# A change to a kernel

A Trainium2 kernel in raw Bass. Each change is traced through the code before it is run; then its result is given, and at the end why.

## The inputs

From the reference program:

~~~python
D_MODEL = 2048
BATCH = 1
SEQ = 256
DEPTH = 2
HEAD_DIM = 128
N_HEADS = D_MODEL // HEAD_DIM
A_Q_HEADS = N_HEADS // 2
A_KV_HEADS = A_Q_HEADS // 4
A_HALF_WINDOW = 128
B_HEADS = N_HEADS - A_Q_HEADS
B_CONFIGS = ((128, 1), (512, 4), (2048, 16))
C_HEADS = N_HEADS
GRID_W = 64
NA_KH = 8
NA_KW = 16
RMS_EPS = 1e-5
NEG = -1e30
A_Q_COLS = A_Q_HEADS * HEAD_DIM
A_KV_COLS = A_KV_HEADS * HEAD_DIM
B_COLS = B_HEADS * HEAD_DIM
AB_WIDTH = A_Q_COLS + B_COLS
AB_SPLITS = (A_Q_COLS,
             A_Q_COLS + A_KV_COLS,
             A_Q_COLS + 2 * A_KV_COLS,
             A_Q_COLS + 2 * A_KV_COLS + B_COLS,
             A_Q_COLS + 2 * A_KV_COLS + 2 * B_COLS,
             A_Q_COLS + 2 * A_KV_COLS + 3 * B_COLS)
AB_IN_COLS = A_Q_COLS + 2 * A_KV_COLS + 3 * B_COLS + AB_WIDTH
C_WIDTH = C_HEADS * HEAD_DIM
C_IN_COLS = 4 * C_WIDTH
DEPTH_2 = 1
POOL_WINDOWS = (2, 4, 8, 16)
POOL_GROUPS = 4
POOL_GROUP_DIM = D_MODEL // 16
GDN_HEAD_DIM = 128
GDN_CONV = 4
def setup_inputs(seed=0):
    out = dict(first_inputs(seed))
    for name, value in second_inputs(seed + 1).items():
        if name != "x":
            out[name + "_2"] = value
    return out
def setup_inputs(seed=0):
    import zlib
    import numpy as np
    out = dict(_drawn_inputs(seed))
    spreads = {}
    factors = {'ln_ab': 7.675,
     'sink_a': 4.877,
     'ln_c': 8.0,
     'rpb_c': 4.262,
     'norm1_w_2': 3.823,
     'pool_b_2': 64.0,
     'gdn_norm_w_2': 23.605,
     'lru_conv_b_2': 10.573,
     'lru_ba_2': 200.0,
     'lru_bx_2': 198.16,
     'norm2_w_2': 12.386,
     'final_norm_w_2': 22.687,
     'pool_scale_2': 7.782}
    for name, (base, spread) in spreads.items():
        noise = np.random.default_rng([zlib.crc32(name.encode()), seed]).standard_normal(out[name].shape)
        drawn = base * np.exp(spread * noise) if base else spread * noise
        out[name] = __import__('jax').numpy.asarray(drawn.astype(out[name].dtype))
    for name, factor in factors.items():
        out[name] = (out[name] * factor).astype(out[name].dtype)
    return out
~~~

## The kernel

This version passes the check below. Parts that the changes do not touch are left out, as marked.

~~~python
from contextlib import ExitStack
import concourse.bass as bass
from concourse import mybir
F32, FR = mybir.dt.float32, mybir.dt.float32r
ALU, ACT, AX_X = mybir.AluOpType, mybir.ActivationFunctionType, mybir.AxisListType.X
P = 128
S = 256
D = 2048
NT = S // P
NK = D // P
PANEL = 512
QK = 4
# ... lines 13 to 20 left out
GDN_H = 6
LRU_B = 6
POOL_G = 4
FFN_GROUPS = 3
N_AB, N_OUT, N_C, N_IN2, N_FFN = 13, 4, 16, 10, 12
AT_AB = 0
AT_OUT_AB = AT_AB + N_AB
AT_C = AT_OUT_AB + N_OUT
AT_OUT_C = AT_C + N_C
AT_IN2 = AT_OUT_C + N_OUT
AT_OUT2 = AT_IN2 + N_IN2
# ... lines 32 to 35 left out
AB_PANELS = ((0, 0), (AB_KV, 16), (512, 4), (AB_BQ, 8), (AB_BK, 20), (AB_BV, 24),
# ... lines 37 to 41 left out
AB_BY_TOKEN, C_BY_TOKEN = (5, 8), (2, 5, 8, 11)
# ... lines 43 to 47 left out
U0, Q0, K0, V0, Z0, XR0, GR0, CONV0, SPARE0 = 0, 4, 10, 16, 22, 28, 34, 40, 58
SQ0 = CONV0 + 6
PR_LN_AB, PR_LN_C, PR_N1, PR_N2 = 0, 16, 32, 48
# ... lines 51 to 56 left out
M_LEVEL, M_NAT, M_T, M_LE, M_GT, M_ONES, M_POOLW = 0, 7, 8, 9, 10, 11, 12
class Chain:
    def __init__(self, eng, sem):
        self.eng, self.sem, self.n = eng, sem, 0
# ... lines 61 to 68 left out
def program(nc, a):
    ctx = ExitStack()
    with ctx:
        def sb(name, shape, dt=F32):
            return ctx.enter_context(nc.sbuf_tensor(name, shape, dt))
        def sem(name):
            return ctx.enter_context(nc.semaphore(name))
        resid = sb("resid", [P, NT, D])
        act_x = sb("act_x", [P, NK, 2, S], FR)
        act_hi, act_lo = act_x[:, :, 0, :], act_x[:, :, 1, :]
        raw = sb("raw", [P, 4, QK, PANEL])
        w_hi = sb("w_hi", [P, 2, QK, PANEL], FR)
        w_lo = sb("w_lo", [P, 2, QK, PANEL], FR)
        work = sb("work", [P, 28, S])
        ident = sb("ident", [P, P])
# ... lines 84 to 92 left out
        with nc.sbuf_tensor("proj", [P, 64, S], F32) as proj:
# ... lines 94 to 97 left out
        acc = ctx.enter_context(nc.psum_tensor("acc", [P, 2, 2 * PANEL], F32))
        aux = ctx.enter_context(nc.psum_tensor("aux", [P, 4, PANEL], F32))
# ... lines 100 to 106 stand in the diff
        low_copied, summed, evacuated = sem("low_copied"), sem("summed"), sem("evacuated")
        resid_normed = sem("resid_normed")
        squares, squares_of_f, x_f_ready = (sem(n) for n in ("squares", "squares_of_f", "x_f_ready"))
# ... lines 110 to 139 left out
        level_open, level_first, level_masked, by_vector, x_init, x_turned, x_copied, x_next, w1_ready, w1_out, z_ready_inv = (
            sem(n) for n in ("level_open", "level_first", "level_masked", "by_vector", "x_init", "x_turned", "x_copied",
                             "x_next", "w1_ready", "w1_out", "z_ready_inv"))
        x_back_mm, x_back = sem("x_back_mm"), sem("x_back")
# ... lines 144 to 150 stand in the diff
            sem(n) for n in ("ff_conv", "ff_gelu", "ff_scaled", "ff_val", "ff_split", "final_landed"))
        T = lambda b: work[:, 2 * b:2 * b + 2, :]
# ... lines 153 to 191 left out
        wide = lambda v: v.rearrange("p k n -> p (k n)").rearrange("p (k n) -> p k n", n=S)
# ... lines 193 to 198 left out
        tiles = lambda first, n: proj[:, first:first + n, :]
        blocks = lambda first, n: proj[:, first:first + n // 2, :].rearrange("p a (b s) -> p (a b) s", b=2)
        wblocks = lambda first, n: work[:, first:first + n // 2, :].rearrange("p a (b s) -> p (a b) s", b=2)
        consts = wblocks(20, 16)
        const = lambda i: consts[:, i, :]
# ... lines 204 to 223 left out
        gB, gX, gXT = blocks(Q0, 12), blocks(K0, 12), blocks(V0, 12)
        gU = blocks(CONV0 + 12, 12)
        gBm, gW1 = blocks(CONV0, 12), blocks(GR0, 12)
        gram = lambda h: wblocks(2 * h, 4)
        u_bank, carry_bank = acc[:, 1, :], aux[:, 0:2, :].rearrange("p b n -> p (b n)")
        norm_bank = lambda j: aux[:, 3, :] if j == 2 else acc[:, 1, j * PANEL:(j + 1) * PANEL]
# ... lines 230 to 235 stand in the diff
            return bass.AP(tensor=vector.tensor, offset=0, ap=[[0, P], [1, n]])
        block = ctx.enter_context(nc.Block())
# ... lines 238 to 248 left out
        def _(sp):
            def load(gp, dst, src, chunks=range(4)):
                for c in chunks:
                    sp.wait_ge(lo_ready, 4 * gp - 3 + c)
                    sp.dma_start(dst(c), src(c)).then_inc(raw_landed[c], 16)
# ... lines 254 to 265 left out
            def load_x(i):
                cols = slice(i * PANEL, (i + 1) * PANEL)
                sp.dma_start(resid[:, :, cols], x_rows[:, :, cols]).then_inc(x_landed[i], 16)
            def load_middle():
                for out, src in (
# ... lines 271 to 275 left out
                    sp.dma_start(out, src).then_inc(mid_landed, 16)
            def load_small():
                for out, src in (
                        (gate_w.rearrange("p (k n) -> p k n", k=NK),
                         a["w_in_2"][:, IN2_GATES:IN2_GATES + 12].rearrange("(k p) n -> p k n", p=P)),
                        (a_log, row_of(a["gdn_a_log_2"], GDN_H)),
                        (dt_bias, row_of(a["gdn_dt_bias_2"], GDN_H))):
# ... lines 283 to 295 stand in the diff
            sp.dma_start(ident[:], a["ident"]).then_inc(const_landed, 16)
            for i in range(3):
                rows = a[f"rows{i}"]
                sp.dma_start(work[0:rows.shape[0], i, 0:P], rows).then_inc(const_landed, 16)
            load_first(2)
# ... lines 301 to 305 left out
            for p, (col, _) in enumerate(AB_PANELS):
# ... lines 307 to 310 left out
                if p == 2:
                    sp.dma_start(cmask, a["cmask"]).then_inc(mask_landed, 16)
# ... lines 313 to 323 left out
            sp.wait_ge(gated, 8)
            sp.dma_start(lnf, row_of(a["ln_f"], D)).then_inc(lnf_landed, 16)
# ... lines 326 to 344 left out
            for t in range(NT):
                for i, piece in enumerate(PIECES):
                    sp.wait_ge(out_ready, 2 * t + i + 1)
                    sp.dma_start(a["out"][t * P:(t + 1) * P, piece], resid[:, t, piece]).then_inc(stored, 16)
            sp.wait_ge(stored, 16 * 3 * NT)
        @block.scalar
        def _(act):
            chain = Chain(act, act_chain)
            copy = lambda out, in_, **k: nc.scalar.activation(out, in_, ACT.Copy, **k)
            def split(gp, c, first=False):
                act.wait_ge(raw_landed[c], 16 * gp + 16)
                if not first:
                    act.wait_ge(w_used, 4 * gp + c - 1)
                copy(w_hi[:, c % 2], raw[:, c]).then_inc(hi_ready, 1)
            def low_to(gp, h, out, flip):
                act.wait_ge(w_used, 4 * gp + (2 * h + 2))
                copy(out, halves(h ^ flip)[:, :, 1, :]).then_inc(low_copied, 1)
            def panel(gp, out, between=None, late=False, flip=0):
                for c in range(4):
                    if c % 2 == 1 and not (late and c == 1):
                        low_to(gp, c // 2, out(c // 2), flip)
                    if c < 2:
                        split(gp, c + 2)
                    else:
                        split(gp + 1, c - 2)
                    if late and c == 1:
                        if gp == AT_IN2:
                            act.wait_ge(resid_normed, 1)
                        low_to(gp, 0, out(0), flip)
                    if between:
                        between(c)
# ... lines 376 to 463 left out
            def turn_out(layer, n, b):
# ... lines 465 to 468 left out
                if layer == 0:
                    copy(PT(b), aux[:, 3, :].rearrange("p (k s) -> p k s", k=NT)).then_inc(probs_out, 1)
                else:
                    copy(windows(flat_work, 8 + 2 * b), windows(flat_aux, 6)).then_inc(probs_out, 1)
# ... lines 473 to 483 left out
            def high(layer, j):
# ... lines 485 to 488 left out
                copy(out, y).then_inc(y_hi, 1)
# ... lines 490 to 506 left out
            def mixers(p, c):
                f = nc.scalar.activation
                bank = aux[:, 0, 2 * P:2 * P + 24].rearrange("p (t n) -> p t n", t=NT)
                if (p, c) == (0, 0):
                    act.wait_ge(mid_landed, 16 * 8)
                    copy(gw_hi, gate_w).then_inc(gw_high, 1)
                if (p, c) == (0, 3):
                    act.wait_ge(gates_mm, 1)
                    copy(gates_t, aux[0:12, 0, 0:S]).then_inc(gates_out, 1)
# ... lines 516 to 532 left out
                if (p, c) == (4, 0):
                    act.wait_ge(lru_sig, LRU_B)
# ... lines 535 to 542 left out
                if (p, c) == (4, 2):
                    act.wait_ge(evacuated, 2 * (AT_IN2 + 4))
                    f(tiles(GR0, LRU_B), tiles(GR0, LRU_B), ACT.Gelu_apprx_tanh).then_inc(lru_gelu, 1)
                if (p, c) == (4, 3):
                    act.wait_ge(lru_m2, 1)
                    f(tiles(XR0, LRU_B), tiles(XR0, LRU_B), ACT.Sqrt).then_inc(lru_mult, 1)
# ... lines 549 to 554 left out
                if at in (23, 28, 32, 36):
                    x = (23, 28, 32, 36).index(at)
                    q = tiles(CONV0 + 4 * x, 4)
                    act.wait_ge(conv_done, LRU_B + 4 * x + 4)
# ... lines 559 to 577 left out
            def middle():
                f = nc.scalar.activation
                bank4 = lambda v: v.rearrange("p (a b) -> p a b", a=4)
                act.wait_ge(conv_done, LRU_B + 18)
                f(tiles(CONV0 + 16, 2), tiles(CONV0 + 16, 2), ACT.Silu).then_inc(silu_done, 1)
# ... lines 583 to 585 left out
                copy(act_hi[:, POOL_G + GDN_H:NK, :], tiles(XR0, LRU_B)).then_inc(mid_hi, 1)
                def turned_inverse(g):
                    act.wait_ge(x_turned, g + 1)
                    copy(gXT[:, 4 * g:4 * g + 4, :], bank4(x_bank(g))).then_inc(x_copied, 1)
# ... lines 590 to 596 left out
                def first_product(r, g):
                    act.wait_ge(w1_ready, 3 * r + g + 1)
                    copy(gW1[:, 4 * g:4 * g + 4, :], bank4(aux[:, g, :])).then_inc(w1_out, 1)
                turned_inverse(0)
                beta_values(0)
                first_product(0, 0)
# ... lines 603 to 605 left out
                first_product(0, 1)
                first_product(0, 2)
# ... lines 608 to 616 stand in the diff
                split(AT_OUT2, 2)
                for j in range(3):
                    act.wait_ge(go_ready, j + 1)
                    f(tiles(SQ0 + 2 * j, 2), aux[:, j, :].rearrange("p (a s) -> p a s", a=2), ACT.Square
# ... lines 621 to 623 left out
                for j in range(3):
                    act.wait_ge(go_y, j + 1)
                    copy(act_hi[:, POOL_G + 2 * j:POOL_G + 2 * j + 2, :], tiles(K0 + 2 * j, 2)).then_inc(mid_hi, 1)
            def ffn():
# ... lines 628 to 652 left out
                def last_panels(gp):
# ... lines 654 to 657 left out
                    for c in range(2):
                        act.wait_ge(raw_landed[c], 16 * gp + 16)
                        copy(late(2 * c), raw[:, c]).then_inc(hi_ready, 1)
                    for c in range(2, 4):
                        act.wait_ge(raw_landed[c], 16 * gp + 16)
                        act.wait_ge(w_used, 4 * gp + c - 3)
                        copy(w_hi[:, c - 2], raw[:, c]).then_inc(hi_ready, 1)
                    summed_squares(4, gp - (N_OUT - 1), N_OUT - 2)
                    for t in range(NT):
# ... lines 667 to 674 left out
                        copy(resid[:, t, LEFT], x_f[:, t, LEFT], scale=rstd[:, t:t + 1]).then_inc(out_left, 1)
# ... lines 676 to 681 left out
            act.dma_start(xt[:, 0:4, :], a["xt"][0:PANEL, :].rearrange("(k p) s -> p k s", p=P)).then_inc(xt_landed[0], 16)
            act.dma_start(sinks[:, 0:A_HEADS], row_of(a["sink_a"], A_HEADS)).then_inc(sinks_landed, 16)
            def first_high(i):
                act.wait_ge(xt_landed[i], 16)
                for kb in range(4 * i, 4 * i + 4):
                    ins = copy(act_hi[:, kb, :], xt[:, kb, :], scale=first_gain[:, kb:kb + 1])
# ... lines 688 to 691 left out
            act.wait_ge(ones_ready, 1)
            nc.scalar.activation(std, ones[:, 0:NT], ACT.Sqrt).then_inc(chain.sem, 1)
# ... lines 694 to 701 stand in the diff
            def last_of_x(c):
                if c == 0:
# ... lines 704 to 710 left out
            def parameters(c):
                if c == 0:
                    act.wait_ge(params_turned, 3)
                    copy(params[:, 0:PR_END], aux[:, 2, 0:PR_END]).then_inc(params_ready, 1)
# ... lines 715 to 752 left out
        def _(dve):
# ... lines 754 to 757 left out
            def split(gp, c):
                dve.wait_ge(hi_ready, 4 * gp + c + 1)
                tt(w_lo[:, c % 2], raw[:, c], w_hi[:, c % 2].bitcast(F32), ALU.subtract).then_inc(lo_ready, 1)
            def panel(gp, out, between=None, before=None, late=False, unfinished=False):
                for c in range(3 if unfinished else 4):
                    if before:
                        before(c)
                    if c == (2 if late else 1):
                        dve.wait_ge(w_used, 4 * gp + 2)
                        out(0)
                    if c == 3:
                        dve.wait_ge(w_used, 4 * gp + 4)
                        out(1)
                    if c < 2:
                        split(gp, c + 2)
                    else:
                        split(gp + 1, c - 2)
                    if between:
                        between(c)
# ... lines 777 to 794 left out
            def to_tile(tile, h, n, flip=0):
                out = proj[:, tile + 2 * h:tile + 2 * h + 2, :]
                dve.wait_ge(low_copied, 2 * n + h + 1)
                tt(out, halves(h ^ flip)[:, :, 0, :], out, ALU.add).then_inc(summed, 1)
                dve.wait_ge(summed, 2 * n + h + 1)
                tt(out, out, scaled_tokens(2), ALU.mult).then_inc(evacuated, 1)
            def add_resid(i, parity):
                cols = resid[:, :, bass.ds(i * PANEL, PANEL)]
                tt(cols, cols, acc[:, parity, :].rearrange("p (t n) -> p t n", t=NT), ALU.add).then_inc(evacuated, 2)
# ... lines 804 to 814 left out
            def diagonal(k, scale):
                if k > 0:
                    dve.wait_ge(scale_mm, k)
                tt(scale_diag[:], ident[:].unsqueeze(1).broadcast_to([P, NT, P]),
                   scale.unsqueeze(2).broadcast_to([P, NT, P]), ALU.mult).then_inc(scale_diag_ready, 1)
# ... lines 820 to 832 left out
            def sum_and_gain(gp0, gain, landed):
                def after(i, parity):
                    add_resid(i, parity)
                    if isinstance(i, int) and i == 0:
                        dve.wait_ge(landed, 16)
# ... lines 838 to 863 left out
            def out_panels(k, gp0, out, gain, x_hi, x_lo, begun=False):
                for i in range(N_OUT):
                    def between(c):
                        if c == 2 and i > 0:
                            low_of_x(k, i - 1, gain, x_hi, x_lo)
                    out_panel(gp0 + i, lambda: out(i), between, begun=begun and i == 0)
                low_of_x(k, N_OUT - 1, gain, x_hi, x_lo)
# ... lines 871 to 928 left out
            def low(layer, j):
                dve.wait_ge(y_hi, 4 * layer + j + 1)
                four = slice(4 * j, 4 * j + 4)
# ... lines 932 to 934 left out
                tt(out, y, hi, ALU.subtract).then_inc(y_lo, 1)
            def finish(layer, gp, n):
                def between(c):
# ... lines 938 to 947 left out
                        low(layer, 1)
                    else:
# ... lines 950 to 955 stand in the diff
                    for out, x, tap, bias_ in zip(outs, ins_, taps, biases):
                        w = tap(n_taps - 1 - j)
# ... lines 958 to 970 left out
            def conv_qkv(n):
                dve.wait_ge(conv_begun, n + 1)
                conv_rows([proj[:, CONV0 + n, :]], [proj[:, Q0 + n, :]],
                          [lambda j: params[:, PR_GDN_CONV + 18 * j + n:PR_GDN_CONV + 18 * j + n + 1]],
                          [None], 4, begun=1).then_inc(conv_done, 1)
            def mixers(p, c):
# ... lines 977 to 985 left out
                if (p, c) == (0, 1):
                    dve.wait_ge(gw_high, 1)
                    tt(gw_lo, gate_w, gw_hi.bitcast(F32), ALU.subtract).then_inc(gw_low, 1)
# ... lines 989 to 1029 left out
                if (p, c) == (4, 2):
                    dve.wait_ge(lru_ab, 1)
                    chain.link(tt(m2, lru_a, lru_a, ALU.mult))
                    stt(m2, m2, 1.0, work[:, 0:LRU_B, :], ALU.add, ALU.mult).then_inc(lru_m2, 1)
# ... lines 1034 to 1085 left out
            def middle():
                four = lambda v, g: v[:, 4 * g:4 * g + 4, :]
                bank4 = lambda v: v.rearrange("p (a b) -> p a b", a=4)
# ... lines 1089 to 1111 left out
                dve.wait_ge(gram_masked, GDN_H)
                mask(2, M_LEVEL, level_first)
                dve.wait_ge(x_init, 2)
                mask(1, M_LEVEL + 1, by_vector)
                first_inverse(2)
                dve.wait_ge(x_init, 3)
# ... lines 1118 to 1128 stand in the diff
                        dve.wait_ge(x_back_mm, 3 * r + g + 1)
                        if last:
# ... lines 1131 to 1145 stand in the diff
                    corner = gXT[upper, 4 * g:4 * g + 4, lower]
                    tt(corner, corner, bank4(aux[:, g, :])[upper, :, lower], ALU.subtract).then_inc(x_next, 1)
                heads = lambda v, t: v[:, t * GDN_H:(t + 1) * GDN_H, :]
                six = lambda v: v[:, 0:GDN_H * P].rearrange("p (a b) -> p a b", a=GDN_H)
# ... lines 1150 to 1169 left out
                for j in range(3):
                    tt(four(gW1, j), bank4(aux[:, j, :]),
                       go_norm[:, 4 * j:4 * j + 4].unsqueeze(2).broadcast_to([P, 4, P]), ALU.mult).then_inc(go_scaled, 1)
                def low_part(j):
                    dve.wait_ge(mid_hi, j + 2)
                    hi = act_hi[:, POOL_G + 2 * j:POOL_G + 2 * j + 2, :].bitcast(F32)
                    tt(act_lo[:, POOL_G + 2 * j:POOL_G + 2 * j + 2, :], y(j), hi, ALU.subtract).then_inc(gdn_split, 1)
                dve.wait_ge(silu_done, 6)
                for j in range(3):
                    dve.wait_ge(go_turned, j + 1)
                    stt(y(j), norm_bank(j).rearrange("p (a s) -> p a s", a=2), params[:, PR_GN:PR_GN + 1],
                        tiles(Z0 + 2 * j, 2), ALU.mult, ALU.mult).then_inc(go_y, 1)
# ... lines 1182 to 1184 left out
            def ffn():
# ... lines 1186 to 1228 left out
                def down(g, last=False):
                    gp = g * N_FFN + (AT_FFN + 8)
                    if last:
# ... lines 1232 to 1236 left out
                        for c in range(2):
                            dve.wait_ge(hi_ready, 4 * (gp + 3) + c + 1)
# ... lines 1239 to 1263 left out
            dve.wait_ge(gain_landed, 16)
# ... lines 1265 to 1282 left out
            for p in range(1, N_AB - 1):
                tile, flip = AB_PANELS[p][1], flipped(p, AB_BY_TOKEN)
                hooks = attend(0, AB_FIRST_HEAD[p]) if p in AB_FIRST_HEAD else {}
                if p in AB_BY_TOKEN:
                    out_panel(AT_AB + p, lambda: to_tokens(tile, flip), **hooks)
# ... lines 1288 to 1294 stand in the diff
                if c == 2:
                    rows = token_scale[:].rearrange("p (t n) -> p t n", t=NT)
                    chain.link(tt(scale_diag[:], rows, ident[:].unsqueeze(1).broadcast_to([P, NT, P]), ALU.mult))
                    chain.link(nc.vector.tensor_reduce(rstd, scale_diag[:], AX_X, ALU.add))
            panel(AT_C, first_out(1, 0, LOW_C), scales_by_column)
            panel(AT_C + 1, lambda h: to_tile(16, h, LOW_C + 1))
            out_panel(AT_C + 2, lambda: to_tokens(32, 0))
            for r in range(2):
                for i, (tile, step, head) in enumerate(C_SIX):
                    p = 6 * r + 3 + i
                    flip = flipped(p, C_BY_TOKEN)
                    hooks = {} if head is None else attend(1, 8 * r + head)
                    if p in C_BY_TOKEN:
                        out_panel(AT_C + p, lambda: to_tokens(step * r + tile, flip), **hooks)
                    else:
                        panel(AT_C + p, lambda h: to_tile(step * r + tile, h, LOW_C + p - ahead(p, C_BY_TOKEN), flip),
# ... lines 1311 to 1317 stand in the diff
                panel(AT_IN2 + p, lambda h: to_tile(4 * IN2_PANELS[p], h, LOW_IN2 + p), lambda c: mixers(p, c),
                      unfinished=p == N_IN2 - 1)
            middle()
            out_panels(3, AT_OUT2, lambda i: add_resid(i, i % 2), PR_N2, ff_hi, ff_lo, begun=True)
# ... lines 1322 to 1341 left out
        def _(pool):
            chain = Chain(pool, pool_chain)
            copy = nc.gpsimd.tensor_copy
# ... lines 1345 to 1354 left out
            add, mul, sub = ALU.add, ALU.mult, ALU.subtract
# ... lines 1356 to 1370 left out
            def level(g, mask):
                return tt(gBm[:, 4 * g:4 * g + 4, :], gB[:, 4 * g:4 * g + 4, :],
                          mask.unsqueeze(1).broadcast_to([P, 4, P]), mul)
            def first_level(g):
                pool.wait_ge(gram_masked, 2 * g + 2)
                level(g, const(M_LEVEL)).then_inc(level_first, 1)
            first_level(0)
# ... lines 1378 to 1388 stand in the diff
                   const(M_LEVEL + 6)[:, upper].unsqueeze(1).broadcast_to([P, 4, P // 2]), mul).then_inc(level_masked, 1)
            with pool.Fori(0, FFN_GROUPS) as g:
                with pool.Fori(0, 4) as i:
                    pool.wait_ge(evacuated, 2 * (g * N_FFN + i) + 2 * (AT_FFN + 5))
                    y = ff_gate[:, bass.ds(4 * i, 4), :]
                    hi, lo = act_hi[:, bass.ds(4 * i, 4), :], act_lo[:, bass.ds(4 * i, 4), :]
                    copy(hi, y).then_inc(ff_val, 1)
# ... lines 1396 to 1398 left out
        def _(pe):
            mm = nc.tensor.matmul
            def token_panel(gp, bank, between=None):
                pe.wait_ge(evacuated, 2 * gp - 1)
                out = lambda t: acc[:, bank, t * PANEL:(t + 1) * PANEL]
                for c in range(4):
                    x = lambda v, k, t: v[:, 4 * c + k, t * P:(t + 1) * P]
                    pe.wait_ge(hi_ready, 4 * gp + c + 1)
                    for k in range(QK):
                        for t in range(NT):
                            mm(out(t), x(act_hi, k, t), w_hi[:, c % 2, k, :], start=(c == 0 and k == 0), stop=False)
                            mm(out(t), x(act_lo, k, t), w_hi[:, c % 2, k, :], start=False, stop=False)
                    pe.wait_ge(lo_ready, 4 * gp + c + 1)
                    for k in range(QK):
                        for t in range(NT):
                            ins = mm(out(t), x(act_hi, k, t), w_lo[:, c % 2, k, :], start=False,
                                     stop=(c == 3 and k == QK - 1))
# ... lines 1416 to 1422 stand in the diff
                        pe.wait_ge(evacuated, 2 * gp - 2 + 2 * h)
# ... lines 1424 to 1430 stand in the diff
                        for j in range(2):
                            for k in range(4 * q, 4 * q + 4):
                                mm(out(j), wide(w_hi[:, c % 2])[:, k, j * P:(j + 1) * P],
                                   x[:, 8 * r + k, :, :].rearrange("p a s -> p (a s)"),
                                   start=(r == 0 and k == 0), stop=False, skip_group_check=True)
                        if within and q == 0:
                            within(c)
                    if amid:
                        amid(c)
                    pe.wait_ge(lo_ready, 4 * gp + c + 1)
                    for j in range(2):
                        for k in range(8):
                            ins = mm(out(j)[:, 0:S], wide(w_lo[:, c % 2])[:, k, j * P:(j + 1) * P],
                                     x[:, 8 * r + k, 0, :], start=False, stop=(r == 1 and k == 7),
                                     skip_group_check=True)
                    ins.then_inc(w_used, 1)
                    if between:
                        between(c)
            def out_part(c, part):
# ... lines 1450 to 1452 left out
                if part == 0:
                    pe.wait_ge(mid_split, c + 1)
                    pe.wait_ge(hi_ready, 4 * gp + c + 1)
# ... lines 1456 to 1467 left out
            def deproject(gp0, n, hi, lo, ready=None, between=None, order=range(4), begun=0):
                for i in range(n):
# ... lines 1470 to 1473 left out
                    for c in range(begun if i == 0 else 0, 4):
# ... lines 1475 to 1479 left out
                        pe.wait_ge(hi_ready, 4 * gp + c + 1)
# ... lines 1481 to 1490 left out
            def last_panel(gp):
                pe.wait_ge(evacuated, 2 * gp - 2)
                for t in range(NT):
                    out = acc[:, 1, t * PANEL:(t + 1) * PANEL]
                    for c in range(4):
                        if t == 0:
                            pe.wait_ge(hi_ready, 4 * gp + c + 1)
# ... lines 1498 to 1532 left out
            def turn_params():
                pe.wait_ge(const_landed, 16 * 4)
                at = 0
                for i in range(3):
                    n = a[f"rows{i}"].shape[0]
                    nc.tensor.transpose(aux[:, 2, at:at + n], work[0:n, i, 0:P], ident[0:n, 0:n]
                                        ).then_inc(params_turned, 1)
# ... lines 1540 to 1545 stand in the diff
                        turn_summed(k, gp0, 3)
                def amid(c):
                    if k == 2 and c == 0:
                        turn_summed(k, gp0, 3)
                    if k == 0 and c == 2:
# ... lines 1551 to 1557 stand in the diff
                q, k = proj[:, n, :], proj[:, key_tile(layer, n), :]
                early = lambda m: isinstance(n, int) and n < m and layer == 0
                if turned_v(layer, n):
# ... lines 1561 to 1614 left out
            def attention_layer(layer):
# ... lines 1616 to 1626 left out
                else:
# ... lines 1628 to 1630 left out
                    for r in range(2):
                        for i, (_, _, head) in enumerate(C_SIX):
# ... lines 1633 to 1636 left out
                            else:
                                panel(AT_C + p, act_x, hook, flip=flipped(p, C_BY_TOKEN),
                                      after_out=p - 1 in C_BY_TOKEN)
                    panel(AT_C + N_C - 1, act_x, finish(1))
            def mixers(p, c):
# ... lines 1642 to 1677 left out
                if 6 <= p < 9 and c == 2:
                    x = p - 6
                    pe.wait_ge(sq_ready, x + 1)
                    if x == 0:
                        pe.wait_ge(lru_sig, LRU_B)
# ... lines 1683 to 1698 left out
            def middle():
# ... lines 1700 to 1722 left out
                def first_product(g):
                    for i in range(4):
                        ins = mm(aux[:, g, i * P:(i + 1) * P], gBm[:, 4 * g + i, :], gXT[:, 4 * g + i, :],
                                 start=True, stop=True)
                    ins.then_inc(w1_ready, 1)
                pe.wait_ge(evacuated, 2 * AT_OUT2 - 1)
# ... lines 1729 to 1732 left out
                pe.wait_ge(level_masked, 1)
                pe.wait_ge(gram_masked, GDN_H)
# ... lines 1735 to 1739 left out
                pe.wait_ge(by_vector, 1)
                first_product(1)
                pe.wait_ge(x_copied, 3)
                pe.wait_ge(by_vector, 2)
                first_product(2)
# ... lines 1745 to 1766 stand in the diff
                        pe.wait_ge(level_masked, 3 * 5 + g - 1)
                        pe.wait_ge(x_next, 3 * 5 + g - 2)
                        for i in range(4):
                            m = 4 * g + i
# ... lines 1771 to 1776 stand in the diff
                        ins.then_inc(x_back_mm, 1)
                    for g in range(3):
                        pe.wait_ge(w1_out, 3 * 5 + g + 1)
                        pe.wait_ge(x_back, 3 * 5 + g - 2)
                        for i in range(4):
                            m = 4 * g + i
# ... lines 1783 to 1791 stand in the diff
                out_part(0, 1)
                pe.wait_ge(x_next, 3 * 6)
                for h in range(GDN_H):
                    ins = mm(u_bank[:, h * P:(h + 1) * P], gXT[:, 2 * h, :], bV[:, 2 * h, :], start=True, stop=True)
# ... lines 1796 to 1830 left out
            deproject(AT_OUT_AB, N_OUT, ff_hi, ff_lo, lambda c: pe.wait_ge(y_lo, c + 1),
                      between=turning(1, AT_OUT_AB))
            attention_layer(1)
            deproject(AT_OUT_C, N_OUT, ff_hi, ff_lo, lambda c: pe.wait_ge(y_lo, 4 + c + 1),
# ... lines 1835 to 1839 left out
            def mixed(c):
                pe.wait_ge(gdn_split, c)
# ... lines 1842 to 1853 left out
def shape_constants():
# ... lines 1855 to 1869 left out
    level = [(q[:, None] // (2 * b) == q[None, :] // (2 * b)) & (q[:, None] % (2 * b) >= b) & (q[None, :] % (2 * b) < b)
# ... lines 1871 to 1917 left out
~~~

## The check

Each version is built for the chip and then run in the instruction-level simulator with its race detector on. The run must end, and the outputs must be finite and agree with the reference within bounds. A version can fail by a data race, a semaphore race, a deadlock, NaN or inf, wrong values, a read of memory that it has not written, or a refusal by the build. The simulator fills memory that was never written with NaN and refuses most reads of bytes that still belong to an earlier tile.

## Change 1, to the kernel above

~~~diff
--- before.py
+++ after.py
@@ -100,7 +100,7 @@
         rpb_rows = a["rpb_rows"]
         x_landed = [sem(f"x_landed{i}") for i in range(4)]
         xt_landed = [sem(f"xt_landed{i}") for i in range(4)]
-        gain_landed = sem("gain_landed")
+        gain_landed, first_landed, first_half = sem("gain_landed"), sem("first_landed"), sem("first_half")
         const_landed, sinks_landed = sem("const_landed"), sem("sinks_landed")
         raw_landed = [sem(f"raw_landed{c}") for c in range(4)]
         hi_ready, lo_ready, w_used = sem("hi_ready"), sem("lo_ready"), sem("w_used")
@@ -144,7 +144,7 @@
         u_mm, u_out, carry_mm, rhs_ready = sem("u_mm"), sem("u_out"), sem("carry_mm"), sem("rhs_ready")
         go_ready, go_sq, go_eps, go_root, go_scaled, go_turned, go_y = (
             sem(n) for n in ("go_ready", "go_sq", "go_eps", "go_root", "go_scaled", "go_turned", "go_y"))
-        mid_hi, mid_split, gdn_split = sem("mid_hi"), sem("mid_split"), sem("gdn_split")
+        mid_hi, mid_split, gdn_split, rows_out = sem("mid_hi"), sem("mid_split"), sem("gdn_split"), sem("rows_out")
         gw_high, gw_low, gates_out, gates_turned = (
             sem(n) for n in ("gw_high", "gw_low", "gates_out", "gates_turned"))
         ff_conv, ff_gelu, ff_scaled, ff_val, ff_split, final_landed = (
@@ -230,6 +230,9 @@
         acc_bank = lambda i: acc[:, i // 2, (i % 2) * PANEL:(i % 2 + 1) * PANEL]
         half_bank = lambda g: (aux[:, 3, :] if g == 2 else acc_bank(2 + g)).rearrange("p (a b) -> p a b", a=4)
         upper, lower = slice(0, P // 2), slice(P // 2, P)
+        side = lambda v, b, k: v.rearrange("p (n t b) -> p n t b", t=2, b=b)[:, :, k, :]
+        sides = lambda v, b, k: v.rearrange("p a (n t b) -> p a n t b", t=2, b=b)[:, :, :, k, :]
+        span = lambda r: 2 ** (r + 1)
         x_bank = lambda g: acc_bank(0) if g == 0 else aux[:, 3, :]
         v_bank = lambda g: acc_bank((1, 0, 2)[g])
         def row_of(vector, n):
@@ -283,13 +286,18 @@
                     sp.dma_start(out, src).then_inc(mid_landed, 16)
             def load_first(c):
                 sp.dma_start(wide(raw[:, c]), up_piece(a["w_in_ab"], 0)(c)).then_inc(raw_landed[c], 16)
+            def load_half(q, landed):
+                sp.dma_start(wide(raw[:, 0])[:, 4 * q:4 * q + 4, :],
+                             a["w_in_ab"][q * PANEL:(q + 1) * PANEL, 0:S].rearrange("(k p) n -> p k n", p=P)
+                             ).then_inc(landed, 16)
             def load_xt(i):
                 sp.dma_start(xt[:, 4 * i:4 * i + 4, :],
                              a["xt"][i * PANEL:(i + 1) * PANEL, :].rearrange("(k p) s -> p k s", p=P)
                              ).then_inc(xt_landed[i], 16)
             sp.dma_start(first_gain, a["ln_ab_cols"]).then_inc(gain_landed, 16)
-            load_first(0)
+            load_half(0, first_landed)
             load_xt(1)
+            load_half(1, raw_landed[0])
             load_xt(2)
             load_first(1)
             load_xt(3)
@@ -608,9 +616,15 @@
                 beta_values(2)
                 act.wait_ge(evacuated, 2 * AT_OUT2)
                 f(tiles(Z0, GDN_H), tiles(Z0, GDN_H), ACT.Silu).then_inc(silu_done, 1)
-                with act.Fori(1, 5) as r:
+                for r in range(1, 5):
                     for g in range(3):
-                        first_product(r, g)
+                        act.wait_ge(x_next, 3 * r + g - 2)
+                        copy(gW1[:, 4 * g:4 * g + 4, lower].rearrange("p a (n b) -> p a n b", b=span(r)),
+                             sides(gXT[:, 4 * g:4 * g + 4, :], span(r), 0)).then_inc(rows_out, 1)
+                    for g in range(3):
+                        act.wait_ge(w1_ready, 3 * r + g + 1)
+                        copy(gW1[upper, 4 * g:4 * g + 4, upper], aux[upper, g, 0:2 * P].rearrange("p (a b) -> p a b", a=4)
+                             ).then_inc(w1_out, 1)
                 for g in range(3):
                     act.wait_ge(w1_ready, 3 * 5 + g + 1)
                     copy(gW1[upper, 4 * g:4 * g + 4, lower], bank4(aux[:, g, :])[upper, :, lower]).then_inc(w1_out, 1)
@@ -694,8 +708,11 @@
             chain.n += 1
             act.wait_ge(gain_landed, 16)
             first_high(0)
-            split(0, 0, first=True)
+            act.wait_ge(first_landed, 16)
+            copy(wide(w_hi[:, 0])[:, 0:4, :], wide(raw[:, 0])[:, 0:4, :]).then_inc(first_half, 1)
             first_high(1)
+            act.wait_ge(raw_landed[0], 16)
+            copy(wide(w_hi[:, 0])[:, 4:8, :], wide(raw[:, 0])[:, 4:8, :]).then_inc(hi_ready, 1)
             first_high(2)
             split(0, 1, first=True)
             first_high(3)
@@ -950,6 +967,7 @@
                         low(layer, 2)
                 panel(gp, lambda h: to_tile(Z_TILE + 12, h, n), between)
                 gate(layer, 3)
+                split(gp + 1, 2)
                 low(layer, 3)
             def conv_rows(outs, ins_, taps, biases, n_taps, begun=0):
                 for j in range(begun, n_taps):
@@ -1118,11 +1136,15 @@
                 mask(2, M_LEVEL + 1, by_vector)
                 dve.wait_ge(w_used, 4 * AT_OUT2)
                 to_tile(4 * IN2_PANELS[N_IN2 - 1], 1, LOW_IN2 + N_IN2 - 1)
-                split(AT_OUT2, 1)
                 def better(r, last=False, amid=None):
                     for g in range(3):
                         dve.wait_ge(z_ready_inv, 3 * r + g + 1)
-                        tt(four(gXT, g), four(gXT, g), bank4(aux[:, g, :]), ALU.subtract).then_inc(x_next, 1)
+                        if r == 0:
+                            tt(four(gXT, g), four(gXT, g), bank4(aux[:, g, :]), ALU.subtract).then_inc(x_next, 1)
+                        else:
+                            new = sides(four(gXT, g), span(r), 1)
+                            tt(new, new, aux[:, g, 0:2 * P].rearrange("p (a n b) -> p a n b", a=4, b=span(r)),
+                               ALU.subtract).then_inc(x_next, 1)
                     if amid:
                         amid()
                     for g in range(3):
@@ -1131,15 +1153,16 @@
                             nc.vector.tensor_copy(gX[upper, 4 * g:4 * g + 4, upper], half_bank(g)[upper, :, upper]
                                                   ).then_inc(x_back, 1)
                         else:
-                            nc.vector.tensor_copy(four(gX, g), bank4(acc_bank(g))).then_inc(x_back, 1)
+                            nc.vector.tensor_copy(gX[upper, 4 * g:4 * g + 4, :], bank4(acc_bank(g))[upper]
+                                                  ).then_inc(x_back, 1)
                 def low_of(y, first, n):
                     tt(act_lo[:, first:first + n, :], y, act_hi[:, first:first + n, :].bitcast(F32), ALU.subtract
                        ).then_inc(mid_split, 1)
                 dve.wait_ge(mid_hi, 1)
-                better(0, amid=lambda: low_of(tiles(U0, POOL_G), 0, POOL_G))
-                better(1, amid=lambda: low_of(tiles(XR0, LRU_B), POOL_G + GDN_H, LRU_B))
-                with dve.Fori(2, 4) as r:
-                    better(r)
+                better(0, amid=lambda: split(AT_OUT2, 1))
+                better(1, amid=lambda: low_of(tiles(U0, POOL_G), 0, POOL_G))
+                better(2, amid=lambda: low_of(tiles(XR0, LRU_B), POOL_G + GDN_H, LRU_B))
+                better(3)
                 better(4, last=True)
                 for g in range(3):
                     dve.wait_ge(z_ready_inv, 3 * 5 + g + 1)
@@ -1288,7 +1311,8 @@
                 else:
                     panel(AT_AB + p, lambda h: to_tile(tile, h, p - ahead(p, AB_BY_TOKEN), flip), **hooks)
             finish(0, AT_AB + N_AB - 1, LOW_C - 1)
-            out_panels(1, AT_OUT_AB, lambda i: add_resid(i, i % 2), PR_LN_C, act_hi, act_lo)
+            out_panels(1, AT_OUT_AB, lambda i: add_resid(i, i % 2), PR_LN_C, act_hi, act_lo,
+                       begun=True)
             chain.link(nc.vector.memset(work[:, 4:8, :].rearrange("p (b t) s -> p b (t s)", b=2)[:, :, KEYS:KEYS_AT + S], 0.0))
             token_norm(1, 1e-5)
             def scales_by_column(c):
@@ -1311,7 +1335,7 @@
                               **hooks)
             finish(1, AT_C + N_C - 1, LOW_IN2 - 1)
             with_gain = sum_and_gain(AT_OUT_C, lnf, lnf_landed)
-            out_panels(2, AT_OUT_C, lambda i: with_gain(i, i % 2), PR_N1, act_hi, act_lo)
+            out_panels(2, AT_OUT_C, lambda i: with_gain(i, i % 2), PR_N1, act_hi, act_lo, begun=True)
             two_norms(2)
             panel(AT_IN2, first_out(2, 4 * IN2_PANELS[0], LOW_IN2), lambda c: mixers(0, c), late=True)
             for p in range(1, N_IN2):
@@ -1378,11 +1402,15 @@
             first_level(1)
             pool.wait_ge(x_init, 1)
             level(0, const(M_LEVEL + 1)).then_inc(level_masked, 1)
-            with pool.Fori(0, 4) as r:
+            pool.wait_ge(by_vector, 2)
+            for r in range(1, 5):
                 for g in range(3):
-                    pool.wait_ge(w1_ready, 3 * r + g + 1)
-                    pool.sem_inc(level_open, 1)
-                    level(g, consts[:, r + (M_LEVEL + 2), :]).then_inc(level_masked, 1)
+                    b = span(r)
+                    pool.wait_ge(w1_ready, 3 * r + g - 2)
+                    tt(gBm[:, 4 * g:4 * g + 4, upper].rearrange("p a (n b) -> p a n b", b=b),
+                       sides(gB[:, 4 * g:4 * g + 4, :], b, 0),
+                       side(const(M_LEVEL + 1 + r), b, 0).unsqueeze(1).broadcast_to([P, 4, P // (2 * b), b]), mul
+                       ).then_inc(level_masked, 1)
             for g in range(3):
                 pool.wait_ge(w1_ready, 3 * 4 + g + 1)
                 tt(gBm[:, 4 * g:4 * g + 4, upper], gB[:, 4 * g:4 * g + 4, upper],
@@ -1416,7 +1444,8 @@
                     ins.then_inc(w_used, 1)
                     if between:
                         between(c)
-            def panel(gp, x, between=None, ready=None, within=None, amid=None, after_out=False, flip=0):
+            def panel(gp, x, between=None, ready=None, within=None, amid=None, after_out=False, flip=0,
+                      begun=False):
                 for c in range(4):
                     h, r = c // 2, c % 2
                     if r == 0 and after_out:
@@ -1424,7 +1453,8 @@
                     elif r == 0 and gp > 0:
                         pe.wait_ge(evacuated, 2 * gp - 1 + h)
                     out = lambda j: acc[:, h ^ flip, j * PANEL:(j + 1) * PANEL]
-                    pe.wait_ge(hi_ready, 4 * gp + c + 1)
+                    if not (begun and c == 0):
+                        pe.wait_ge(hi_ready, 4 * gp + c + 1)
                     for q in range(2):
                         if ready and h == 0:
                             ready(2 * r + q)
@@ -1540,6 +1570,10 @@
                     at += n
             def first_of(k, gp0=0):
                 def ready(quarter):
+                    if k == 0 and quarter == 0:
+                        pe.wait_ge(first_half, 1)
+                    if k == 0 and quarter == 1:
+                        pe.wait_ge(hi_ready, 1)
                     pe.wait_ge(lo_act, 4 * k + quarter + 1)
                 def within(c):
                     if k in (1, 3) and c == 0:
@@ -1551,7 +1585,7 @@
                         turn_params()
                     if c == (3 if k == 0 else 2 if k == 2 else 1):
                         spread_scale(k)
-                return {"ready": ready, "within": within, "amid": amid, "after_out": k > 0}
+                return {"ready": ready, "within": within, "amid": amid, "after_out": k > 0, "begun": k == 0}
             def turn_v_and_scores(layer, n, b):
                 n0 = HEADS * layer
                 pe.wait_ge(evacuated, 2 * needs(layer, n))
@@ -1745,22 +1779,36 @@
                 pe.wait_ge(silu_done, 5)
                 pe.wait_ge(evacuated, 2 * AT_OUT2)
                 turn_values(2)
-                def better(r, first=False):
-                    for g in () if first else range(3):
+                def first_better():
+                    for g in range(3):
+                        pe.wait_ge(w1_out, g + 1)
+                        for i in range(4):
+                            m = 4 * g + i
+                            ins = mm(aux[:, g, i * P:(i + 1) * P], gX[:, m, :], gW1[:, m, :], start=True, stop=True)
+                        ins.then_inc(z_ready_inv, 1)
+                def better(r):
+                    b = span(r)
+                    for g in range(3):
                         pe.wait_ge(level_masked, 3 * r + g - 1)
                         pe.wait_ge(x_next, 3 * r + g - 2)
-                        first_product(g)
-                    for g in () if first else range(3):
                         for i in range(4):
-                            ins = nc.tensor.transpose(acc_bank(g)[:, i * P:(i + 1) * P], gXT[:, 4 * g + i, :], ident[:])
+                            m = 4 * g + i
+                            ins = mm(aux[upper, g, i * P // 2:(i + 1) * P // 2], gBm[:, m, upper],
+                                     side(gXT[:, m, :], b, 1), start=True, stop=True)
+                        ins.then_inc(w1_ready, 1)
+                    for g in range(3):
+                        pe.wait_ge(rows_out, 3 * r + g - 2)
+                        for i in range(4):
+                            ins = nc.tensor.transpose(acc_bank(g)[upper, i * P:(i + 1) * P],
+                                                      gW1[:, 4 * g + i, lower], ident[:])
                         ins.then_inc(x_back_mm, 1)
                     for g in range(3):
                         pe.wait_ge(w1_out, 3 * r + g + 1)
-                        if not first:
-                            pe.wait_ge(x_back, 3 * r + g - 2)
+                        pe.wait_ge(x_back, 3 * r + g - 2)
                         for i in range(4):
                             m = 4 * g + i
-                            ins = mm(aux[:, g, i * P:(i + 1) * P], gX[:, m, :], gW1[:, m, :], start=True, stop=True)
+                            ins = mm(aux[:, g, i * P // 2:(i + 1) * P // 2], gX[upper, m, :], gW1[upper, m, upper],
+                                     start=True, stop=True)
                         ins.then_inc(z_ready_inv, 1)
                 def last_better():
                     for g in range(3):
@@ -1771,6 +1819,7 @@
                             ins = mm(aux[upper, g, i * P + P // 2:(i + 1) * P], gBm[:, m, upper], gXT[:, m, lower],
                                      start=True, stop=True)
                         ins.then_inc(w1_ready, 1)
+                    for g in range(3):
                         for i in range(4):
                             ins = nc.tensor.transpose(half_bank(g)[upper, i, upper], gXT[upper, 4 * g + i, upper],
                                                       ident[upper, upper])
@@ -1783,9 +1832,9 @@
                             ins = mm(aux[upper, g, i * P + P // 2:(i + 1) * P], gX[upper, m, upper], gW1[upper, m, lower],
                                      start=True, stop=True)
                         ins.then_inc(z_ready_inv, 1)
-                better(0, first=True)
+                first_better()
                 pe.wait_ge(gv_ready, 3)
-                with pe.Fori(1, 5) as r:
+                for r in range(1, 5):
                     better(r)
                 last_better()
                 out_part(0, 0)
~~~

### Trace

1. The hunks, in order.
 - Semaphores `first_landed`, `first_half`, `rows_out` are added.
 - `side`, `sides` and `span(r) = 2 ** (r + 1)` are added.
 - SP loads `raw[:, 0]` in two halves.
 - ACT `middle` replaces the loop over r by static rounds 1 to 4, using half of `gW1` for rows and half for products.
 - ACT start copies chunk 0 of `w_hi` in two halves.
 - DVE `finish` gains `split(gp + 1, 2)`; two `out_panels` gain `begun=True`.
 - DVE `middle` moves `split(AT_OUT2, 1)` and both `low_of` calls; it subtracts only half the columns of `gXT` and copies only `gX[upper]`.
 - Pool builds a compact `gBm[:, upper]` and drops the `level_open` increment.
 - PE `panel` and `first_of` wait for halves; PE `better` is rewritten over `aux` banks 0-2 and `acc_bank(0..2)`; `last_better` has its loop divided.

2. First load. `load_half(q, ...)` reads rows `q*512` to `(q+1)*512`, columns 0:256, into k slots 4q..4q+3 of `wide(raw[:, 0])`, which is [P, 8, 256]. PE chunk 0 has h=0, r=0 and uses `x[:, 8 * r + k]` for k 0..7, so rows 0..1023. The layout agrees. `raw_landed[0]` still gets exactly 16 for this load, so later waits of `16 * gp + 16` keep their meaning. The first half has its own semaphore, so no shared count of two DMAs in flight arises.

3. First use. Does PE read an unwritten half? For c=0, `ready(0)` waits `first_half` 1 before k 0..3, and `ready(1)` waits `hi_ready` 1 before k 4..7. DVE's low part reads all of `raw[:, 0]` after `hi_ready` 1; ACT waited on both DMAs before that increment, and ACT is strict FIFO. `first_high(1)` now stands before `hi_ready` 1, but its printed wait is only on `xt_landed[1]`, fed by SP. No cycle shows.

4. DVE `finish`. After `panel(gp)`, splits (gp+1,0) and (gp+1,1) are done. The new `split(gp + 1, 2)` waits `hi_ready >= 4(gp+1)+3`; ACT gives it after `w_used >= 4(gp+1)+1`, that is, after PE's chunk 0 of the out projection. Could chunk 0 wait for `low(layer, 3)`, which now follows? Its condition is `y_lo, c + 1`, or `4 + c + 1`, with c=0, so only the first low is needed. ACT's high for j=3 needs `gate(layer, 3)`, which stands before the new split. The overwritten `w_lo[:, 0]` was read by chunk 0, which that same `w_used` covers.

5. Does `begun` skip exactly that one split? The body of `out_panel` is left out. The existing use for `AT_OUT2` has ACT `split(AT_OUT2, 2)` in `middle`, while chunk 3 needs PE's chunk 1 to be used first. That is consistent with one split done ahead. Order of `lo_ready` stays 0, 1, 2.

6. Masks. `level` in `shape_constants` keeps row high and column low inside 2b. `upper` is `slice(0, P // 2)`, columns 0..63, so the last level (b=64) is side 0. Round r uses `M_LEVEL + 1 + r`: r=1 gives +2, b=4=`span(1)`; r=4 gives +5, b=32=`span(4)`. The old loop index 0..3 with `M_LEVEL + 2` gives the same masks. Shapes: `gBm[:, .., upper]` as [P,4,64/b,b], `sides(gB)` as [P,4,128/2b,b], mask broadcast to the same. All agree, with three free dims, which fit the three 3-D patterns of tensor_tensor.

7. Algebra. The full update is XT minus XT·Lᵀ·XT. Lᵀ·XT has nonzero rows only on the low side and, XT being block diagonal at size b, nonzero columns only on the high side. PE computes `gBm[:, m, upper]` (low columns) against `side(gXT, b, 1)`: 64 by 64. The transpose takes `gW1[:, .., lower]` = `sides(gXT, b, 0)`, giving X rows of the low side, [64, 128]. The second product has K=64, `gX[upper, m, :]` by `gW1[upper, m, upper]`, output [128, 64] in `aux[:, g, i*64:(i+1)*64]`. DVE subtracts `aux[:, g, 0:256]` viewed (4, n, b) from side 1. Both compact orders are (n, b). High rows receive zero, as X[low, high] is zero at this level. Values match.

8. Legality. The moving operand is [P, n, b] while the output is a plain [64, 64]; element counts match, 64 each per partition. The passing code flattens its multi-dim moving operand at `p a s -> p (a s)`, so whether the builder compares ranks is not shown, and the Trainium skill does not say. This leaves some risk. Output partitions 0..63 start at 0, and K=64 operands start at partition 0 on both sides.

9. Counts of round r=1. Pool: `w1_ready` 1, 2, 3, the products of round 0, before overwriting `gBm` group g; `by_vector` 2 covers DVE's earlier writes. PE: `level_masked` 2, 3, 4, where one Pool level came before, and `x_next` 1, 2, 3 from `better(0)`. ACT rows: `x_next` 1, 2, 3, implying `z_ready_inv` g+1, so the old `gW1` read is over. PE transposes: `rows_out` 1, 2, 3, then `x_back_mm` 1, 2, 3, which DVE `better(0)` awaits. PE second product: `w1_out` 4, 5, 6 and `x_back` 1, 2, 3. Round 3: `level_masked` 8..10, `x_next` 7..9, `rows_out` 7..9, `w1_out` 10..12, `x_back` 7..9. Round 4: `rows_out` 10..12, `w1_out` 13..15, `x_back` 10..12. Every count has its producer.

10. Overwrites of SBUF. ACT rewrites `gW1[:, lower]` for r after `x_next` of r-1; that follows the second product of r-1, later than its transposes in PE's order, and the skill page on TensorE states matmuls complete in program order. DVE writes `gXT` side 1 after `z_ready_inv`, which follows `w1_out` of r; ACT queued all three row copies before those, so its reads are over. DVE writes `gX[upper]` only after all three `z_ready_inv` waits of that round.

11. PSUM. The first product overwrites `aux` g after `x_next`, when DVE's read is over; the second after `w1_out`, when ACT's read is over. Transposes of r into `acc_bank(g)` follow PE's `x_back` waits of r-1. For r=1, `gv_ready` 3 precedes. In `last_better`, `half_bank(0)` is `acc_bank(2)`; DVE's last read of it was covered by `x_back` 12 in `better(4)`. No bank × quadrant conflict, the warning of the PSUM page, appears. Each start clears flags only, and no product accumulates over several matmuls.

12. Deadlock in `middle`. `split(AT_OUT2, 1)` now runs inside `better(0)`; ACT's matching copy belongs to the preceding panel. `mid_split` is awaited by `out_part(0, 0)`, after `last_better`, while the low parts come in rounds 1 and 2. Tiles U0 (0..3) and XR0 (28..33) overlap neither `gXT` (16..21), `gX` (10..15) nor `gW1` (34..39). PE's `x_back` of r waits for DVE after that `amid`, which needs nothing from PE's later work.

13. `level_open` loses its printed increments. No printed line waits on it; hidden lines could, but none is shown.

14. Weighing. No fault follows from the printed lines. The riskiest new access is ACT's write of `gW1[:, lower]` against PE's reads of it, closed by `act.wait_ge(x_next, 3 * r + g - 2)`. What remains open is the builder's view of the strided moving operand, the hidden body of `out_panel`, and `level_open`. The forecast is a pass.

Verdict before the run: it passes the check (chance of passing: 81 in 100).

### Result

The version passed the check.

## Why change 1 passed

A near version was refused by the build:

~~~text
AssertionError: matmul: the stationary operand (lhsT) lowers to [[16384, 128], [8, 16], [1, 4]], which must be a [K, M] pattern with exactly one free dimension (got 3 dims including the partition dim); slice or rearrange lhsT so its free dims merge (the compiler back end: "RHS AP can only have one free dimension")
  line 1422, in program: @block.tensor
  line 1883, in _: middle()
  line 1833, in middle: better(r)
  line 1797, in better: ins = nc.tensor.transpose(acc_bank(g)[upper, i * P:(i + 1) * P],
~~~

From that version to this one:

~~~diff
--- before.py
+++ after.py
@@ -145,5 +145,5 @@
         go_ready, go_sq, go_eps, go_root, go_scaled, go_turned, go_y = (
             sem(n) for n in ("go_ready", "go_sq", "go_eps", "go_root", "go_scaled", "go_turned", "go_y"))
-        mid_hi, mid_split, gdn_split = sem("mid_hi"), sem("mid_split"), sem("gdn_split")
+        mid_hi, mid_split, gdn_split, rows_out = sem("mid_hi"), sem("mid_split"), sem("gdn_split"), sem("rows_out")
         gw_high, gw_low, gates_out, gates_turned = (
             sem(n) for n in ("gw_high", "gw_low", "gates_out", "gates_turned"))
@@ -617,5 +617,9 @@
                 act.wait_ge(evacuated, 2 * AT_OUT2)
                 f(tiles(Z0, GDN_H), tiles(Z0, GDN_H), ACT.Silu).then_inc(silu_done, 1)
-                with act.Fori(1, 5) as r:
+                for r in range(1, 5):
+                    for g in range(3):
+                        act.wait_ge(x_next, 3 * r + g - 2)
+                        copy(gW1[:, 4 * g:4 * g + 4, lower].rearrange("p a (n b) -> p a n b", b=span(r)),
+                             sides(gXT[:, 4 * g:4 * g + 4, :], span(r), 0)).then_inc(rows_out, 1)
                     for g in range(3):
                         act.wait_ge(w1_ready, 3 * r + g + 1)
@@ -1794,7 +1798,8 @@
                         ins.then_inc(w1_ready, 1)
                     for g in range(3):
+                        pe.wait_ge(rows_out, 3 * r + g - 2)
                         for i in range(4):
                             ins = nc.tensor.transpose(acc_bank(g)[upper, i * P:(i + 1) * P],
-                                                      side(gXT[:, 4 * g + i, :], b, 0), ident[:])
+                                                      gW1[:, 4 * g + i, lower], ident[:])
                         ins.then_inc(x_back_mm, 1)
                     for g in range(3):
~~~

The place most easily broken is the operand that PE's `better` gives to `nc.tensor.transpose`. That operand is the stationary one, and the build's message requires a [K, M] pattern with exactly one free dimension. This rule comes from the message.

The near version passed `side(gXT[:, 4 * g + i, :], b, 0)`. In the first round `span(1)` is 4, so the slice is 16 runs of 4 with step 8. That is the printed `[[16384, 128], [8, 16], [1, 4]]`, whose 16384 is the row of `proj`, 64 × 256.

This version has ACT pack those columns into `gW1[:, 4 * g:4 * g + 4, lower]`. PE then transposes `gW1[:, 4 * g + i, lower]`, 64 adjacent elements. The other stationary operands, `gBm[:, m, upper]` and `gX[upper, m, :]`, also have one free dimension. The strided `side(gXT[:, m, :], b, 1)` is a moving operand, which the build took.

The added copy needs order. `act.wait_ge(x_next, 3 * r + g - 2)` places it after DVE's update and the last product that read `gW1`; `pe.wait_ge(rows_out, 3 * r + g - 2)` places the transpose after it.

On a chip. No chip run of this version is shown, and a pass in the simulator leaves that open.

The trace in hindsight. The forecast was right. Steps 7, 9 and 10 carried it: the packed rows, their counts and the reuse of `gW1`. Recounted, `rows_out` and `x_next` are 1 to 3 in round 1 and 10 to 12 in round 4, and `w1_out` is 13 to 15 there. 

The trace missed the stationary operand's rule: step 8 asked only about the moving one, so the purpose of the ACT copy stayed unnamed. The pass settles that doubt: the build and simulator accept a two-free-dimension moving operand with a flat output. It also settles, for the simulator, the `level_open` doubt of step 13. Step 5 rested on the left-out body of `out_panel`, and step 12 on an ACT copy placed in the preceding panel.

To carry over. When a change slices matmul or transpose operands into interleaved blocks, lower each stationary operand by hand and check that its free dimensions merge into one. If a packing copy is added for that, check its wait against the last readers of the buffer it reuses.
